# A change to a kernel

A Trainium2 kernel in Tile for eight cores. Each change is traced through the code before it is run; then its result is given, and at the end why.

## The inputs

From the reference program:

~~~python
D_MODEL = 2048
BATCH = 1
SEQ = 128
DEPTH = 1
DEC_BATCH = 1
DEC_SEQ = 512
PAST_LEN = 256
GRID_W = 64
HEAD_DIM = 128
ATTN_WIDTH = D_MODEL // 2
NA_HEADS = ATTN_WIDTH // HEAD_DIM
POOL_WIDTH = D_MODEL - ATTN_WIDTH
POOL_GROUPS = 4
POOL_GROUP_WIDTH = POOL_WIDTH // POOL_GROUPS
POOL_WINDOWS = (2, 4, 8, 16)
MIX_WIDTH = ATTN_WIDTH + POOL_WIDTH
IN_WIDTH = 3 * ATTN_WIDTH + POOL_WIDTH
WIN_R_MAX = 8
WIN_C = 16
STRIP_C = 2 * WIN_C
Q_BLOCK = 128
D_FF = ((8 * D_MODEL + 3 * 256 - 1) // (3 * 256)) * 256
EPS = 1e-6
NEG = -1e30
kernel_name = "hybrid_natten_poolmix_flow_step"
_drawn_inputs = setup_float32
def setup_float32(seed: int = 0) -> dict:
    key = jax.random.key(0)
    ks = jax.random.split(key, 24)
    f32 = jnp.float32
    def nrm(k, shape, scale):
        return jax.random.normal(k, shape, f32) * scale
    def gain(k, shape):
        return 1.0 + 0.05 * jax.random.normal(k, shape, f32)
    return {
        "x_prompt": nrm(ks[0], (BATCH, SEQ, D_MODEL), 1.0),
        "x_sample": nrm(ks[1], (DEC_BATCH, DEC_SEQ, D_MODEL), 1.0),
        "cache_k": nrm(ks[2], (DEC_BATCH, DEPTH, PAST_LEN, NA_HEADS, HEAD_DIM), 1.0),
        "cache_v": nrm(ks[3], (DEC_BATCH, DEPTH, PAST_LEN, NA_HEADS, HEAD_DIM), 1.0),
        "c": nrm(ks[4], (DEC_BATCH, D_MODEL), 1.0),
        "c_ctx": nrm(ks[5], (D_MODEL,), 1.0),
        "w_ada": nrm(ks[6], (DEPTH, D_MODEL, 6 * D_MODEL), 0.5 * D_MODEL ** -0.5),
        "b_ada": nrm(ks[7], (DEPTH, 6 * D_MODEL), 0.02),
        "norm1_g": gain(ks[8], (DEPTH, D_MODEL)),
        "w_in": nrm(ks[9], (DEPTH, D_MODEL, IN_WIDTH), D_MODEL ** -0.5),
        "q_norm_g": gain(ks[10], (DEPTH, HEAD_DIM)),
        "k_norm_g": gain(ks[11], (DEPTH, HEAD_DIM)),
        "rpb": nrm(ks[12], (DEPTH, NA_HEADS, 2 * WIN_R_MAX - 1, 2 * WIN_C - 1), 0.1),
        "w_pool": nrm(ks[13], (DEPTH, POOL_GROUPS, POOL_GROUP_WIDTH, POOL_GROUP_WIDTH), POOL_GROUP_WIDTH ** -0.5),
        "pool_scale": gain(ks[14], (DEPTH, POOL_WIDTH)),
        "out_norm_attn_g": gain(ks[15], (DEPTH, ATTN_WIDTH)),
        "out_norm_pool_g": gain(ks[16], (DEPTH, POOL_WIDTH)),
        "w_out": nrm(ks[17], (DEPTH, MIX_WIDTH, D_MODEL), MIX_WIDTH ** -0.5),
        "norm2_g": gain(ks[18], (DEPTH, D_MODEL)),
        "w_gate": nrm(ks[19], (DEPTH, D_MODEL, D_FF), D_MODEL ** -0.5),
        "w_up": nrm(ks[20], (DEPTH, D_MODEL, D_FF), D_MODEL ** -0.5),
        "w_down": nrm(ks[21], (DEPTH, D_FF, D_MODEL), D_FF ** -0.5),
    }
def setup_float32(seed=0):
    import zlib
    import numpy as np
    out = dict(_drawn_inputs(seed))
    spreads = {}
    factors = {'q_norm_g': 7.568,
     'rpb': 7.637,
     'pool_scale': 5.6,
     'out_norm_attn_g': 5.533,
     'out_norm_pool_g': 5.673,
     'norm2_g': 4.224}
    for name, (base, spread) in spreads.items():
        noise = np.random.default_rng([zlib.crc32(name.encode()), seed]).standard_normal(out[name].shape)
        drawn = base * np.exp(spread * noise) if base else spread * noise
        out[name] = __import__('jax').numpy.asarray(drawn.astype(out[name].dtype))
    for name, factor in factors.items():
        out[name] = (out[name] * factor).astype(out[name].dtype)
    return out
def setup_inputs():
    return {k: jnp.asarray(v).astype(jnp.bfloat16) for k, v in setup_float32(0).items()}
~~~

## The kernel

This version passes the check below.

~~~python
import numpy as np
import ml_dtypes
import concourse.bass as bass
import concourse.tile as tile
from concourse import mybir
BF = mybir.dt.bfloat16
F32 = mybir.dt.float32
AF = mybir.ActivationFunctionType
OP = mybir.AluOpType
AX = mybir.AxisListType
GROUPS = [list(range(8))]
EIGHT = ("core_a", "core_b", "hbm")
K = 1024
EPS = 1e-6
P2 = 48 * K
PH = 69 * K
P3 = 90 * K
P4 = 122 * K
P5 = 147 * K
KEYT = {0: [0, 1], 1: [0, 1, 2], 2: [1, 2, 3], 3: [2, 3]}
CHUNKS = ([4, 0, 1], [2, 3])
def input_shard_spec():
    return {
        "cache_k": (None, None, None, EIGHT, None),
        "cache_v": (None, None, None, EIGHT, None),
        "rpb": (None, EIGHT, None, None),
        "w_pool": (None, ("core_a", "core_b"), None, "hbm"),
        "pool_scale": (None, EIGHT),
        "out_norm_attn_g": (None, EIGHT),
        "out_norm_pool_g": (None, EIGHT),
        "w_out": (None, None, EIGHT),
        "norm2_g": (None, EIGHT),
        "w_gate": (None, None, EIGHT),
        "w_up": (None, None, EIGHT),
        "w_down": (None, None, EIGHT),
    }
def _bf(a):
    return np.ascontiguousarray(a).astype(ml_dtypes.bfloat16)
def _raw_pos():
    cb, r, c = np.meshgrid(np.arange(4), np.arange(8), np.arange(16), indexing="ij")
    return (r * 64 + cb * 16 + c).reshape(-1)
def _band(length, w):
    t = np.arange(length)
    lo = np.clip(t - w // 2, 0, length)
    hi = np.clip(t + w // 2, 0, length)
    m = np.zeros((length, length), np.float64)
    for i in range(length):
        m[lo[i]:hi[i], i] = 1.0 / (hi[i] - lo[i])
    return m - np.eye(length)
def _band_table():
    raw = _raw_pos()
    rows = []
    for core in range(8):
        w = (2, 4, 8, 16)[core // 2]
        s = _band(512, w)[np.ix_(raw, raw)].reshape(4, 128, 512)
        p = _band(128, w)
        rows.append(np.concatenate([s[0], s[1], s[2], s[3], p], axis=1))
    return _bf(np.stack(rows))
def _mask_tables():
    onehot = np.zeros((16, 128), np.float32)
    for q in range(128):
        onehot[q % 16, q] = 1.0
    mask = []
    for qb in range(4):
        for kt in KEYT[qb]:
            qc = qb * 16 + np.arange(16)[:, None]
            kc = kt * 16 + np.arange(16)[None, :]
            qs = np.clip(qc - 8, 0, 48)
            mask.append(np.where((kc >= qs) & (kc < qs + 16), 0.0, -1e30))
    return _bf(np.concatenate([onehot] + mask, axis=1))
def kernel(tc: tile.TileContext, ins: dict, outs: list) -> None:
    nc = tc.nc
    V, S, G, PE, SP = nc.vector, nc.scalar, nc.gpsimd, nc.tensor, nc.sync
    cc_np = np.zeros((128, 800), np.float32)
    cc_np[:, 0:128] = np.eye(128)
    cc_np[:, 128:256] = np.eye(128)[::-1]
    cc_np[0:16, 256:544] = _mask_tables().astype(np.float32)
    consts_np = _bf(cc_np)
    consts_np[:, 544:800] = np.ascontiguousarray(np.eye(128, dtype=np.float32)).view(ml_dtypes.bfloat16)
    consts = nc.inline_tensor(consts_np, name="c_all")
    band_c = nc.inline_tensor(_band_table(), name="c_band")
    zero_c = nc.inline_tensor(_bf(np.zeros((1, 512))), name="c_zero")
    rpb_pad = nc.dram_tensor("rpb_pad", [1, 512], BF)
    with (
        tc.sbuf_pool(name="arena", bufs=1) as ar,
        tc.sbuf_pool(name="keep", bufs=1) as kp,
        tc.psum_pool(name="psum", bufs=1) as pp,
    ):
        def at(off, shape, dt, name, bufs=1):
            return ar.tile(shape, dt, name=name, tag=name, offset=off, bufs=bufs)
        def small(shape, dt, name, bufs=1):
            return kp.tile(shape, dt, name=name, tag=name, bufs=bufs)
        def ps_big():
            return pp.tile([128, 1024], F32, name="ps_s", tag="s", bufs=2)
        def ps_po():
            return pp.tile([128, 512], F32, name="ps_po", tag="po", bufs=1)
        def ps_fill():
            return pp.tile([128, 512], F32, name="ps_fill", tag="fill", bufs=1)
        def ps_tp(shape=(128, 1024), dt=BF):
            return pp.tile(list(shape), dt, name="ps_tp", tag="tp", bufs=2)
        def gather(dst, src, stream):
            dst, src = dst.bitcast(F32), src.bitcast(F32)
            with tc.collective(replica_groups=GROUPS, shared_outs=[dst], sems=1, stream=stream) as cc:
                inc = cc.remote_dma_broadcast_einops(
                    dst, src, remote_sem=cc.sems[0], repeat="R p f -> S p R f")
                cc.wait_inc(cc.sems[0], inc, acquire=[dst])
                return cc.last_trigger
        S.preload_act_table_set("natural_log_exp_and_others")
        vecA = small([48, 128], BF, "vecA")
        SP.dma_start(vecA[0:16, :], ins["c"][:].rearrange("o (k p) -> (o k) p", p=128))
        SP.dma_start(vecA[16:32, :], ins["c_ctx"][:].rearrange("(k p) -> k p", p=128))
        cst = small([128, 800], BF, "cst")
        G.dma_start(cst[:], consts[:])
        ident = cst[:, 0:128]
        jrev = cst[:, 128:256]
        mk = cst[0:16, 256:544]
        identf = cst[:, 544:800].bitcast(F32)
        G.dma_start(vecA[32:48, :], ins["norm1_g"][:].rearrange("o (k p) -> (o k) p", p=128))
        pid = nc.partition_id()
        x80 = at(P4, [80, 2048], BF, "x80")
        SP.dma_start(x80[0:64, :], ins["x_sample"][0][bass.ds(pid * 64, 64), :])
        SP.dma_start(x80[64:80, :], ins["x_prompt"][0][bass.ds(pid * 16, 16), :])
        eps = small([128, 1], F32, "eps")
        V.memset(eps[:], EPS)
        onesf = small([128, 128], F32, "onesf")
        V.memset(onesf[:], 1.0)
        ones1 = small([128, 1], BF, "ones1")
        V.memset(ones1[:], 1.0)
        wada = ins["w_ada"][:].rearrange("o (k p) n -> (o p) k n", p=128)
        ada = {}
        def load_ada(j, parts=2):
            t = at(P3, [128, 16, 256], BF, "ada", bufs=4)
            ada[j] = t
            step = 16 // parts
            for h in range(parts):
                SP.dma_start(
                    t[:, h * step:(h + 1) * step, :],
                    wada[:, h * step:(h + 1) * step, bass.ds(pid * 256 + j * 2048, 256)],
                )
        load_ada(1)
        load_ada(0)
        rp = rpb_pad[:]
        S.dma_start(rp, zero_c[:])
        vecB = small([19, 128], BF, "vecB")
        G.dma_start(
            vecB[0:12, :],
            ins["b_ada"][:].rearrange("o (j r t p) -> (o j) r t p", j=6, r=8, t=2)[:, bass.ds(pid, 1), :, :],
        )
        G.dma_start(vecB[12:14, :], ins["norm2_g"][:].rearrange("o (t p) -> (o t) p", p=128))
        for i, n in enumerate(["out_norm_attn_g", "pool_scale", "out_norm_pool_g", "q_norm_g", "k_norm_g"]):
            G.dma_start(vecB[14 + i:15 + i, :], ins[n][:])
        winu = ins["w_in"][:].rearrange("o (k p) n -> (o p) k n", p=128)
        w_qkv = at(P2, [128, 16, 384], BF, "w_qkv")
        w_u = at(P2 + 12 * K, [128, 16, 256], BF, "w_u")
        winq = ins["w_in"][:].rearrange("o (k p) (j n) -> (o p) k j n", p=128, j=4)
        def load_qkv(h):
            for j in range(3):
                SP.dma_start(w_qkv[:, 4 * h:4 * h + 4, j * 128:(j + 1) * 128],
                             winq[:, 4 * h:4 * h + 4, j, bass.ds(pid * 128, 128)])
        def gate(ap):
            V.memset(ap, 0.0)
        load_qkv(0)
        SP.dma_start(rp[:, 16:16 + 465], ins["rpb"][:].rearrange("o h a b -> (o h) (a b)"))
        ptA = ps_tp((128, 48))
        PE.transpose(ptA[:, 0:32], vecA[0:32, :], cst[0:32, 0:32])
        cT = small([128, 48], F32, "cT")
        V.tensor_copy(cT[:, 0:32], ptA[:, 0:32])
        ce = small([128, 32], F32, "ce")
        V.tensor_scalar(ce[:], cT[:, 0:32], -80.0, None, OP.max)
        S.activation(ce[:], ce[:], AF.Exp, scale=-1.0)
        V.tensor_scalar(ce[:], ce[:], 1.0, None, OP.add)
        V.reciprocal(ce[:], ce[:])
        sc = small([128, 16, 2], BF, "sc")
        V.tensor_tensor(
            sc[:].rearrange("p k c -> p c k"),
            ce[:].rearrange("p (c k) -> p c k", c=2),
            cT[:, 0:32].rearrange("p (c k) -> p c k", c=2),
            OP.mult,
        )
        xn = at(P4 + 4 * K, [80, 2048], BF, "xn")
        r1 = small([80, 1], F32, "r1")
        S.activation(xn[:], x80[:], AF.Square, accum_out=r1[:])
        S.activation(r1[:], r1[:], AF.Ln, scale=1.0 / 2048, bias=eps[0:80, 0:1])
        S.activation(r1[:], r1[:], AF.Exp, scale=-0.5)
        V.tensor_scalar(xn[:], x80[:], r1[:, 0:1], None, OP.mult)
        payA = at(P4 + 8 * K, [128, 16, 48], BF, "payA")
        payB = at(P4 + 10 * K, [128, 16, 32], BF, "payB")
        for half in range(2):
            tp = ps_tp()
            for kk in range(8):
                k = half * 8 + kk
                PE.transpose(tp[:, kk * 80:(kk + 1) * 80], xn[:, k * 128:(k + 1) * 128], cst[0:80, 0:80])
            tv = tp[:, 0:640].rearrange("p (k f) -> p k f", f=80)
            ks = slice(half * 8, half * 8 + 8)
            V.tensor_copy(payA[:, ks, 0:32], tv[:, :, 0:32])
            S.activation(payA[:, ks, 32:48], tv[:, :, 64:80], AF.Copy)
            V.tensor_copy(payB[:, ks, :], tv[:, :, 32:64])
        hA = at(P4 + 11 * K, [128, 8, 768], BF, "hA")
        hB = at(P4, [128, 8, 512], BF, "hB")
        hM = at(PH, [128, 16, 640], BF, "hM")
        gather(hA[:], payA[:].rearrange("p k f -> p (k f)"), "xA")
        ptB = ps_tp((128, 68))
        PE.transpose(ptB[:, 0:19], vecB[:], cst[0:19, 0:19])
        PE.transpose(ptB[:, 20:68], vecA[:], cst[0:48, 0:48])
        vb = small([128, 19], F32, "vb")
        V.tensor_copy(vb[:], ptB[:, 0:19])
        V.tensor_copy(cT[:, 32:48], ptB[:, 52:68])
        qs = small([128, 1], F32, "qs")
        V.scalar_tensor_tensor(qs[:], vb[:, 17:18], 128.0 ** -0.5, vb[:, 18:19], OP.mult, OP.mult)
        psop = small([128, 1], F32, "psop")
        V.tensor_tensor(psop[:], vb[:, 15:16], vb[:, 16:17], OP.mult)
        adaS = small([128, 6, 2, 2], F32, "adaS")
        def ada_mm(j):
            for t in range(2):
                ps = ps_fill()
                for k in range(16):
                    PE.matmul(ps[:, 0:2], lhsT=ada[j][:, k, t * 128:(t + 1) * 128],
                              rhs=sc[:, k, :], start=k == 0, stop=k == 15)
                V.tensor_scalar(adaS[:, j, t, :], ps[:, 0:2], vb[:, 2 * j + t:2 * j + t + 1], None, OP.add)
        ada_mm(1)
        ada_mm(0)
        ev1 = small([128, 8, 8], F32, "ev1")
        gather(ev1[:], adaS[:, 0:2, :, :].rearrange("p j t c -> p (j t c)"), "e1")
        gather(hB[:], payB[:].rearrange("p k f -> p (k f)"), "xB")
        s1 = small([128, 2, 16], F32, "s1")
        for c in range(2):
            V.scalar_tensor_tensor(
                s1[:, c, :].rearrange("p (r t) -> p r t", t=2),
                ev1[:, :, 4 + c:8:2], 1.0,
                cT[:, 32:48].rearrange("p (r t) -> p r t", t=2), OP.add, OP.mult)
        gate(w_qkv[0:1, 4:16, 0:384:128])
        for h in range(1, 4):
            load_qkv(h)
        for h in range(2):
            SP.dma_start(
                w_u[:, 8 * h:8 * h + 8, :],
                winu[:, 8 * h:8 * h + 8, bass.ds((pid // 2) * 256 + 3072, 256)],
            )
        chunk = at(P5 + 27 * K, [128, 265], BF, "chunk")
        kgb = small([128, 128], BF, "kgb")
        kg_ap = ins["k_norm_g"][:]
        SP.dma_start(kgb[:], bass.AP(kg_ap.tensor, 0, [[0, 128], [1, 128]]))
        ck = at(P5 + 28 * K, [128, 2, 128], BF, "ck")
        SP.dma_start(ck[:], ins["cache_k"][:].rearrange("a b (t p) h d -> (a b p) t (h d)", p=128))
        cv = at(P5 + 28 * K + 512, [128, 2, 128], BF, "cv")
        SP.dma_start(cv[:], ins["cache_v"][:].rearrange("a b (t p) h d -> (a b p) t (h d)", p=128))
        SP.dma_start(chunk[:], bass.AP(rp.tensor, 0, [[31, 8], [1, 16], [1, 265]]))
        load_ada(2)
        load_ada(4)
        band = at(P5 + 8 * K, [128, 2176], BF, "band")
        SP.dma_start(band[:], band_c[:][bass.ds(pid, 1), :, :].rearrange("o p f -> (o p) f"))
        wp = small([128, 2, 128], BF, "wp")
        SP.dma_start(wp[:], ins["w_pool"][:].rearrange("a b (t p) e -> (a b p) t e", p=128))
        w_out = at(P5, [128, 16, 256], BF, "w_out")
        SP.dma_start(w_out[:], ins["w_out"][:].rearrange("o (k p) n -> (o p) k n", p=128))
        load_ada(3)
        xs = small([128, 5, 256], BF, "xs")
        xs_view = ins["x_sample"][0].rearrange("(r c) d -> r c d", c=64)
        for t in (4, 0, 1, 2, 3):
            if t == 4:
                SP.dma_start(xs[:, t, :], ins["x_prompt"][0][:, bass.ds(pid * 256, 256)])
            else:
                SP.dma_start(xs[:, t, :], xs_view[:, t * 16:(t + 1) * 16, bass.ds(pid * 256, 256)])
        hA4 = hA[:].rearrange("p r (k f) -> p r k f", f=48)
        hB4 = hB[:].rearrange("p r (k f) -> p r k f", f=32)
        def modulate(dst, src, k, cnd, eng):
            scl = s1[:, cnd, k:k + 1]
            sft = ev1[:, k // 2, (k % 2) * 2 + cnd:(k % 2) * 2 + cnd + 1]
            if eng is V:
                V.tensor_scalar(dst, src, scl, sft, OP.mult, OP.add)
            else:
                S.activation(dst, src, AF.Identity, scale=scl, bias=sft)
        def modulate_pair(src4, k, t0, eng):
            modulate(hM[:, k, t0 * 128:t0 * 128 + 256].rearrange("p (b r c) -> p b r c", b=2, c=16),
                     src4[:, :, k, 0:32].rearrange("p r (b c) -> p b r c", b=2), k, 0, eng)
        def hview(t, k):
            return hM[:, k, t * 128:(t + 1) * 128]
        qT = at(P5 + 20 * K, [128, 5, 128], BF, "qT")
        kT = at(P5 + 20 * K + 1280, [128, 5, 128], BF, "kT")
        vt = at(P5 + 20 * K + 2560, [128, 5, 128], BF, "vt")
        pay_p = small([128, 906], BF, "pay_p")
        def qkv_post(t, ps):
            junk = small([128, 128], BF, "junk", bufs=2)
            st = small([128, 2], F32, "st", bufs=2)
            S.activation(junk[:], ps[:, 0:128], AF.Square, accum_out=st[:, 0:1])
            S.activation(junk[:], ps[:, 128:256], AF.Square, accum_out=st[:, 1:2])
            S.activation(st[:], st[:], AF.Ln, scale=1.0 / 128, bias=eps[:, 0:1])
            S.activation(st[:], st[:], AF.Exp, scale=-0.5)
            qk = at(P5 + 24 * K, [128, 256], BF, "qk", bufs=2)
            V.tensor_scalar(qk[:, 0:128], ps[:, 0:128], st[:, 0:1], None, OP.mult)
            V.tensor_scalar(qk[:, 128:256], ps[:, 128:256], st[:, 1:2], None, OP.mult)
            S.activation(vt[:, t, :], ps[:, 256:384], AF.Copy)
            tp = ps_tp()
            PE.transpose(tp[:, 0:128], qk[:, 0:128], ident)
            PE.transpose(tp[:, 128:256], qk[:, 128:256], ident)
            V.tensor_copy(qT[:, t, :], tp[:, 0:128])
            V.tensor_scalar(kT[:, t, :], tp[:, 128:256], qs[:, 0:1], None, OP.mult)
            if t == 4:
                G.tensor_tensor(pay_p[:, 650:778], qk[:, 128:256], kgb[:], OP.mult)
                G.tensor_copy(pay_p[:, 778:906], vt[:, 4, :])
        pqs = ps_big()
        pq = {4: pqs[:, 0:512], 0: pqs[:, 512:1024], 1: ps_fill()}
        for k in range(16):
            modulate(hM[:, k, 512:640].rearrange("p (r c) -> p r c", c=16), hA4[:, :, k, 32:48], k, 1, S)
            modulate_pair(hA4, k, 0, V)
            for t in (4, 0, 1):
                PE.matmul(pq[t][:, 0:384], lhsT=hview(t, k), rhs=w_qkv[:, k, :], start=k == 0, stop=k == 15)
        for t in (4, 0, 1):
            qkv_post(t, pq[t])
        pqs = ps_big()
        pq = {2: pqs[:, 0:512], 3: pqs[:, 512:1024]}
        for k in range(16):
            modulate_pair(hB4, k, 2, V if k % 5 < 3 else S)
            for t in (2, 3):
                PE.matmul(pq[t][:, 0:384], lhsT=hview(t, k), rhs=w_qkv[:, k, :], start=k == 0, stop=k == 15)
        for t in (2, 3):
            qkv_post(t, pq[t])
        ckT = at(P5 + 29 * K, [128, 256], BF, "ckT")
        tpc = ps_tp()
        for i in range(2):
            PE.transpose(tpc[:, i * 128:(i + 1) * 128], ck[:, i, :], ident)
        V.tensor_scalar(ckT[:], tpc[:, 0:256], vb[:, 17:18], 128.0 ** -0.5, OP.mult, OP.mult)
        pay_a = [small([128, 390], BF, "pay_a0"), small([128, 260], BF, "pay_a1")]
        moff = {}
        o = 128
        for qb in range(4):
            moff[qb] = o
            o += 16 * len(KEYT[qb])
        def attention(t):
            ps = ps_big()
            if t == 4:
                nloc, n = 128, 128
                PE.matmul(ps[:, 0:128], lhsT=qT[:, 4, :], rhs=kT[:, 4, :], start=True, stop=True)
            else:
                kts = KEYT[t]
                nk = len(kts)
                nloc = nk * 128
                n = nloc + 256
                PE.matmul(ps[:, 0:nloc], lhsT=qT[:, t, :],
                          rhs=kT[:, kts[0]:kts[0] + nk, :], start=True, stop=False)
                b0 = 16 + (kts[0] - t) * 16
                c3 = chunk[:]
                bias_ap = bass.AP(c3.tensor, c3.offset + b0, [list(c3.ap[0]), [16, nk], [31, 8], [1, 16]])
                PE.matmul(ps[:, 0:nloc], lhsT=jrev, rhs=bias_ap, start=False, stop=False)
                m3 = mk
                mask_ap = bass.AP(m3.tensor, m3.offset + moff[t], [list(m3.ap[0]), [16, nk], [0, 8], [1, 16]])
                PE.matmul(ps[:, 0:nloc], lhsT=mk[:, 0:128], rhs=mask_ap, start=False, stop=True)
                if nk == 2:
                    PE.matmul(ps[:, nloc:nloc + 256], lhsT=qT[:, t, :], rhs=ckT[:], start=True, stop=True)
                else:
                    for i in range(2):
                        PE.matmul(ps[:, nloc + i * 128:nloc + (i + 1) * 128], lhsT=qT[:, t, :],
                                  rhs=ckT[:, i * 128:(i + 1) * 128], start=True, stop=True)
            nm = small([128, 2], F32, "nm", bufs=2)
            V.tensor_reduce(nm[:, 0:1], ps[:, 0:n], AX.X, OP.max, negate=True)
            p = at(P5 + 15 * K, [128, 640], BF, "p", bufs=2)
            S.activation(p[:, 0:n], ps[:, 0:n], AF.Exp, bias=nm[:, 0:1], accum_out=nm[:, 1:2])
            V.reciprocal(nm[:, 1:2], nm[:, 1:2])
            V.tensor_scalar(p[:, 0:n], p[:, 0:n], nm[:, 1:2], None, OP.mult)
            tp = ps_tp()
            nt = n // 128
            for i in range(nt):
                PE.transpose(tp[:, i * 128:(i + 1) * 128], p[:, i * 128:(i + 1) * 128], ident)
            pT = at(P5 + 17 * K + 512, [128, 640], BF, "pT", bufs=2)
            V.tensor_copy(pT[:, 0:n], tp[:, 0:n])
            po = ps_po()
            for i in range(nt):
                if i * 128 < nloc:
                    vv = vt[:, 4 if t == 4 else KEYT[t][i], :]
                else:
                    vv = cv[:, i - nloc // 128, :]
                PE.matmul(po[:, 0:128], lhsT=vv, rhs=pT[:, i * 128:(i + 1) * 128], start=i == 0, stop=i == nt - 1)
            ch = 0 if t in CHUNKS[0] else 1
            i = CHUNKS[ch].index(t)
            pay = pay_a[ch]
            S.activation(pay[:, i * 128:(i + 1) * 128], po[:, 0:128], AF.Copy, scale=vb[:, 14:15])
            sq = small([128, 128], BF, "sq", bufs=2)
            S.activation(sq[:], po[:, 0:128], AF.Square)
            pst = po[:, 256:512]
            PE.matmul(pst[:, 0:1], lhsT=sq[:], rhs=ones1[:], start=True, stop=True)
            so = len(CHUNKS[ch]) * 128 + 2 * i
            V.tensor_copy(pay[:, so:so + 2].bitcast(F32), pst[:, 0:1])
        eva = [at(P4 + 14 * K + 512, [128, 8, 390], BF, "eva0"), at(P4 + 20 * K + 768, [128, 8, 260], BF, "eva1")]
        evp = at(P4, [128, 8, 906], BF, "evp")
        for t in CHUNKS[0]:
            attention(t)
        gather(eva[0][:], pay_a[0][:], "e2a")
        for t in CHUNKS[1]:
            attention(t)
        gather(eva[1][:], pay_a[1][:], "e2b")
        ut = at(P5 + 12 * K + 512, [128, 5, 256], BF, "ut")
        for t in (4, 0, 1, 2, 3):
            ps = ps_fill()
            for k in range(16):
                PE.matmul(ps[:, 0:256], lhsT=hview(t, k), rhs=w_u[:, k, :], start=k == 0, stop=k == 15)
            S.activation(ut[:, t, :], ps[:, 0:256], AF.Copy)
        dT = at(PH, [128, 2, 640], BF, "dT")
        for c in range(2):
            ps = ps_big()
            for t in range(4):
                PE.matmul(ps[:, 0:512], lhsT=ut[:, t, c * 128:(c + 1) * 128],
                          rhs=band[:, t * 512:(t + 1) * 512], start=t == 0, stop=t == 3)
            PE.matmul(ps[:, 512:640], lhsT=ut[:, 4, c * 128:(c + 1) * 128], rhs=band[:, 2048:2176],
                      start=True, stop=True)
            V.tensor_copy(dT[:, c, :], ps[:, 0:640])
        ps = ps_big()
        for (a, b) in ((0, 512), (512, 640)):
            for c in range(2):
                PE.matmul(ps[:, a:b], lhsT=wp[:, c, :], rhs=dT[:, c, a:b], start=c == 0, stop=c == 1)
        sqp = at(P5 + 25 * K, [128, 640], BF, "sqp")
        S.activation(sqp[:], ps[:, 0:640], AF.Square, scale=vb[:, 15:16])
        V.tensor_scalar(pay_p[:, 0:640], ps[:, 0:640], psop[:, 0:1], None, OP.mult)
        pst = ps_fill()
        for t in range(5):
            PE.matmul(pst[:, t:t + 1], lhsT=sqp[:, t * 128:(t + 1) * 128], rhs=ones1[:], start=True, stop=True)
        V.tensor_copy(pay_p[:, 640:650].bitcast(F32), pst[:, 0:5])
        gather(evp[:], pay_p[:], "e2p")
        SP.dma_start(outs[2][0, 0].rearrange("t h d -> t (h d)"), evp[:, :, 650:778])
        SP.dma_start(outs[3][0, 0].rearrange("t h d -> t (h d)"), evp[:, :, 778:906])
        for j in (2, 4, 3):
            ada_mm(j)
        load_ada(5)
        ada_mm(5)
        rowg = small([128, 2, 2, 256], F32, "rowg")
        for gi, j in enumerate((2, 5)):
            for c in range(2):
                ps = ps_fill()
                for t in range(2):
                    dg = small([128, 128], F32, "dg", bufs=2)
                    V.tensor_scalar(dg[:], identf[:], adaS[:, j, t, c:c + 1], None, OP.mult)
                    PE.matmul(ps[:, t * 128:(t + 1) * 128], lhsT=onesf[:], rhs=dg[:], start=True, stop=True)
                S.activation(rowg[:, gi, c, :], ps[:, 0:256], AF.Copy)
        s2 = small([128, 2, 2], F32, "s2")
        for t in range(2):
            V.tensor_scalar(s2[:, t, :], adaS[:, 4, t, :], 1.0, vb[:, 12 + t:13 + t], OP.add, OP.mult)
        wg = at(0, [128, 16, 704], BF, "wg")
        wu = at(22 * K, [128, 16, 704], BF, "wu")
        gsrc = ins["w_gate"][:].rearrange("o (k p) n -> (o p) k n", p=128)
        usrc = ins["w_up"][:].rearrange("o (k p) n -> (o p) k n", p=128)
        for (a, b) in ((0, 256), (256, 512), (512, 704)):
            SP.dma_start(wg[:, :, a:b], gsrc[:, :, a:b])
            SP.dma_start(wu[:, :, a:b], usrc[:, :, a:b])
        wh = at(44 * K, [128, 16, 128], BF, "wh")
        G.tensor_copy(wh[:, :, 0:64], wg[:, :, 640:704])
        G.tensor_copy(wh[:, :, 64:128], wu[:, :, 640:704])
        wd = at(P3, [128, 8, 6, 256], BF, "wd")
        dsrc = ins["w_down"][:].rearrange("o (r f) n -> (o r) f n", r=8)
        for r in range(8):
            SP.dma_start(wd[:, r, 0:5, :], dsrc[r, 0:640, :].rearrange("(t p) n -> p t n", p=128))
        SP.dma_start(wd[0:64, :, 5, :], dsrc[:, 640:704, :].rearrange("r p n -> p r n"))
        x1 = small([128, 5, 256], F32, "x1")
        pay3 = [small([128, 778], BF, "pay3a"), small([128, 516], BF, "pay3b")]
        ev3 = [at(P2, [128, 8, 778], BF, "ev3a"), at(P2 + 12 * K + 512, [128, 8, 516], BF, "ev3b")]
        widths = (386, 256)
        for t in range(2):
            V.tensor_copy(pay3[0][:, t * 386 + 384:t * 386 + 386], adaS[:, 3, t, :])
        rP = small([128, 5], F32, "rP")
        V.tensor_reduce(rP[:], evp[:, :, 640:650].bitcast(F32).rearrange("p r t -> p t r"), AX.X, OP.add)
        S.activation(rP[:], rP[:], AF.Ln, scale=1.0 / 1024, bias=eps[:, 0:1])
        S.activation(rP[:], rP[:], AF.Exp, scale=-0.5)
        for ch, toks in enumerate(CHUNKS):
            nt = len(toks)
            W = widths[ch]
            rA = small([128, 3], F32, "rA", bufs=2)
            V.tensor_reduce(
                rA[:, 0:nt], eva[ch][:, :, nt * 128:nt * 130].bitcast(F32).rearrange("p r t -> p t r"),
                AX.X, OP.add)
            S.activation(rA[:, 0:nt], rA[:, 0:nt], AF.Ln, scale=1.0 / 1024, bias=eps[:, 0:1])
            S.activation(rA[:, 0:nt], rA[:, 0:nt], AF.Exp, scale=-0.5)
            ss2 = small([128, 3], F32, "ss2", bufs=2)
            for i, t in enumerate(toks):
                cnd = 1 if t == 4 else 0
                pa = ps_big()
                for r in range(8):
                    PE.matmul(pa[:, 0:256], lhsT=eva[ch][:, r, i * 128:(i + 1) * 128], rhs=w_out[:, r, :],
                              start=r == 0, stop=r == 7)
                for r in range(8):
                    PE.matmul(pa[:, 256:512], lhsT=evp[:, r, t * 128:(t + 1) * 128], rhs=w_out[:, 8 + r, :],
                              start=r == 0, stop=r == 7)
                ta = small([128, 256], F32, "ta", bufs=2)
                S.activation(ta[:], pa[:, 0:256], AF.Copy, scale=rA[:, i:i + 1])
                V.scalar_tensor_tensor(ta[:], pa[:, 256:512], rP[:, t:t + 1], ta[:], OP.mult, OP.add)
                V.tensor_tensor(ta[:], ta[:], rowg[:, 0, cnd, :], OP.mult)
                V.tensor_tensor(x1[:, t, :], ta[:], xs[:, t, :], OP.add)
                x1b = small([128, 256], BF, "x1b", bufs=2)
                S.activation(x1b[:], x1[:, t, :], AF.Copy)
                junk2 = small([128, 256], BF, "junk2", bufs=2)
                S.activation(junk2[:], x1[:, t, :], AF.Square, accum_out=ss2[:, i:i + 1])
                tp = ps_tp()
                for dt_ in range(2):
                    PE.transpose(tp[:, dt_ * 128:(dt_ + 1) * 128], x1b[:, dt_ * 128:(dt_ + 1) * 128], ident)
                for dt_ in range(2):
                    V.tensor_scalar(pay3[ch][:, dt_ * W + i * 128:dt_ * W + (i + 1) * 128],
                                    tp[:, dt_ * 128:(dt_ + 1) * 128], s2[:, dt_, cnd:cnd + 1], None, OP.mult)
            V.tensor_copy(pay3[ch][:, 2 * W:2 * W + 2 * nt].bitcast(F32), ss2[:, 0:nt])
            gather(ev3[ch][:], pay3[ch][:], "e3%d" % ch)
        aw = [at(P5 + 19 * K, [128, 6, 384], BF, "awA"), at(P5 + 24 * K, [128, 6, 256], BF, "awB")]
        arv = [
            [at(PH, [128, 8, 3, 384], BF, "arA0"), at(P5, [128, 8, 3, 384], BF, "arA1")],
            [at(P4, [128, 8, 3, 256], BF, "arB0"), at(P4 + 12 * K + 256, [128, 8, 3, 256], BF, "arB1")],
        ]
        bgu = small([128, 6, 2, 2], F32, "bgu")
        FT = ([0, 1, 2], [3, 4, 5])
        for ch, toks in enumerate(CHUNKS):
            nt = len(toks)
            W = widths[ch]
            n = nt * 128
            G.memset(aw[ch][64:128, 5, :], 0.0)
            r2 = small([128, 3], F32, "r2", bufs=2)
            V.tensor_reduce(
                r2[:, 0:nt], ev3[ch][:, :, 2 * W:2 * W + 2 * nt].bitcast(F32).rearrange("p r t -> p t r"),
                AX.X, OP.add)
            S.activation(r2[:, 0:nt], r2[:, 0:nt], AF.Ln, scale=1.0 / 2048, bias=eps[:, 0:1])
            S.activation(r2[:, 0:nt], r2[:, 0:nt], AF.Exp, scale=-0.5)
            pr = ps_po()
            for i in range(nt):
                dg = small([128, 128], F32, "dg", bufs=2)
                V.tensor_scalar(dg[:], identf[:], r2[:, i:i + 1], None, OP.mult)
                PE.matmul(pr[:, i * 128:(i + 1) * 128], lhsT=onesf[:], rhs=dg[:], start=True, stop=True)
            rb = at(P5 + 27 * K, [128, 384], F32, "rb", bufs=2)
            S.activation(rb[:, 0:n], pr[:, 0:n], AF.Copy)
            for grp in range(2):
                for slot, ft in enumerate(FT[grp]):
                    ps = ps_big()
                    m = 64 if ft == 5 else 128
                    if ft == 5:
                        for k in range(16):
                            PE.matmul(ps[:, 0:W], lhsT=wh[:, k, :],
                                      rhs=ev3[ch][:, k // 2, (k % 2) * W:(k % 2) * W + W],
                                      start=k == 0, stop=k == 15)
                        gp, up = ps[0:64, 0:512], ps[64:128, 0:512]
                        rbu = rb[64:128, :]
                    else:
                        for (wt, o2) in ((wg, 0), (wu, 512)):
                            for k in range(16):
                                PE.matmul(ps[:, o2:o2 + W], lhsT=wt[:, k, ft * 128:(ft + 1) * 128],
                                          rhs=ev3[ch][:, k // 2, (k % 2) * W:(k % 2) * W + W],
                                          start=k == 0, stop=k == 15)
                        gp, up = ps[:, 0:512], ps[:, 512:1024]
                        rbu = rb
                    if ch == 0:
                        V.tensor_copy(bgu[0:m, ft, 0, :], gp[:, 384:386])
                        V.tensor_copy(bgu[0:m, ft, 1, :], up[:, 384:386])
                    g1 = at(P3 + 24 * K, [128, 384], F32, "g1", bufs=2)
                    u1 = at(P3 + 27 * K, [128, 384], F32, "u1", bufs=2)
                    sg = at(P3 + 30 * K, [128, 384], BF, "sg", bufs=2)
                    V.tensor_tensor(g1[0:m, 0:n], gp[:, 0:n], rb[0:m, 0:n], OP.mult)
                    V.tensor_tensor(u1[0:m, 0:n], up[:, 0:n], rbu[:, 0:n], OP.mult)
                    spans = ((0, 128, 1), (128, 384, 0)) if ch == 0 else ((0, 256, 0),)
                    for (a, b, cnd) in spans:
                        S.activation(sg[0:m, a:b], g1[0:m, a:b], AF.Silu, bias=bgu[0:m, ft, 0, cnd:cnd + 1])
                        V.scalar_tensor_tensor(
                            aw[ch][0:m, ft, a:b],
                            u1[0:m, a:b], bgu[0:m, ft, 1, cnd:cnd + 1], sg[0:m, a:b], OP.add, OP.mult)
                dst = arv[ch][grp]
                gather(dst[:].rearrange("p r t f -> p r (t f)"),
                       aw[ch][:, 3 * grp:3 * grp + 3, :].rearrange("p t f -> p (t f)"), "e4%d%d" % (ch, grp))
        ys_view = outs[1][0].rearrange("(r c) d -> r c d", c=64)
        for ch, toks in enumerate(CHUNKS):
            for i, t in enumerate(toks):
                cnd = 1 if t == 4 else 0
                pd = ps_po() if i % 2 == 0 else ps_fill()
                j = 0
                for grp in range(2):
                    for slot, ft in enumerate(FT[grp]):
                        m = 64 if ft == 5 else 128
                        for r in range(8):
                            PE.matmul(pd[:, 0:256], lhsT=arv[ch][grp][0:m, r, slot, i * 128:(i + 1) * 128],
                                      rhs=wd[0:m, r, ft, :], start=j == 0, stop=j == 47)
                            j += 1
                ty = small([128, 256], F32, "ta", bufs=2)
                V.tensor_tensor(ty[:], pd[:, 0:256], rowg[:, 1, cnd, :], OP.mult)
                fo = small([128, 256], BF, "fo", bufs=2)
                V.tensor_tensor(fo[:], ty[:], x1[:, t, :], OP.add)
                fin = at((ch * 3 + i) * 4 * K, [128, 8, 256], BF, "fin%d" % t)
                gather(fin[:], fo[:], "e5%d" % t)
                if t == 4:
                    SP.dma_start(outs[0][0], fin[:].rearrange("p r f -> p (r f)"))
                else:
                    SP.dma_start(ys_view[:, t * 16:(t + 1) * 16, :], fin[:].rearrange("p r f -> p (r f)"))
~~~

## The check

Each version is built for the chip and then run in the instruction-level simulator with its race detector on. The run must end, and the outputs must be finite and agree with the reference within bounds. A version can fail by a data race, a semaphore race, a deadlock, NaN or inf, wrong values, a read of memory that it has not written, or a refusal by the build. The simulator fills memory that was never written with NaN and refuses most reads of bytes that still belong to an earlier tile. Tile gives a tile its slot at its first write; tiles of one tag take their slots in the order in which the code first writes them, while other ready work may be reordered; a deadlock over slots is found when the kernel is built. The race detector takes semaphore waits and drains, with what follows from them, as order. Queue order serves between TensorE's matmuls and transposes, except in the row-tile case below; on another engine it does not order a compute instruction's write after an earlier compute instruction's read, whatever the distance. It also counts as data races, when nothing orders them, two engines on one PSUM bank and 32-partition quadrant, reads included; two matmuls from different row tiles of one tiling mode into one bank and quadrant; and two Pool instructions in which different Q7 cores both read or both write the same 16 partitions, the cores being counted from each operand's start partition. A wait on an engine's compute instruction covers its earlier compute instructions. Most reads of SBUF or PSUM bytes last written under another tensor's name are refused, padding included.

## Change 1, to the kernel above

~~~diff
--- before.py
+++ after.py
@@ -107,8 +107,8 @@
                 return cc.last_trigger
         S.preload_act_table_set("natural_log_exp_and_others")
         vecA = small([48, 128], BF, "vecA")
-        SP.dma_start(vecA[0:16, :], ins["c"][:].rearrange("o (k p) -> (o k) p", p=128))
-        SP.dma_start(vecA[16:32, :], ins["c_ctx"][:].rearrange("(k p) -> k p", p=128))
+        S.dma_start(vecA[0:16, :], ins["c"][:].rearrange("o (k p) -> (o k) p", p=128))
+        S.dma_start(vecA[16:32, :], ins["c_ctx"][:].rearrange("(k p) -> k p", p=128))
         cst = small([128, 800], BF, "cst")
         G.dma_start(cst[:], consts[:])
         ident = cst[:, 0:128]
@@ -140,15 +140,16 @@
         load_ada(1)
         load_ada(0)
         rp = rpb_pad[:]
-        S.dma_start(rp, zero_c[:])
-        vecB = small([19, 128], BF, "vecB")
+        G.dma_start(rp, zero_c[:])
+        vecB = small([12, 128], BF, "vecB")
+        vecC = small([7, 128], BF, "vecC")
         G.dma_start(
             vecB[0:12, :],
             ins["b_ada"][:].rearrange("o (j r t p) -> (o j) r t p", j=6, r=8, t=2)[:, bass.ds(pid, 1), :, :],
         )
-        G.dma_start(vecB[12:14, :], ins["norm2_g"][:].rearrange("o (t p) -> (o t) p", p=128))
+        G.dma_start(vecC[0:2, :], ins["norm2_g"][:].rearrange("o (t p) -> (o t) p", p=128))
         for i, n in enumerate(["out_norm_attn_g", "pool_scale", "out_norm_pool_g", "q_norm_g", "k_norm_g"]):
-            G.dma_start(vecB[14 + i:15 + i, :], ins[n][:])
+            G.dma_start(vecC[2 + i:3 + i, :], ins[n][:])
         winu = ins["w_in"][:].rearrange("o (k p) n -> (o p) k n", p=128)
         w_qkv = at(P2, [128, 16, 384], BF, "w_qkv")
         w_u = at(P2 + 12 * K, [128, 16, 256], BF, "w_u")
@@ -157,8 +158,8 @@
             for j in range(3):
                 SP.dma_start(w_qkv[:, 4 * h:4 * h + 4, j * 128:(j + 1) * 128],
                              winq[:, 4 * h:4 * h + 4, j, bass.ds(pid * 128, 128)])
-        def gate(ap):
-            V.memset(ap, 0.0)
+        def gate(ap, src):
+            V.tensor_copy(ap, src.unsqueeze(2).to_broadcast(list(ap.shape)) if len(ap.shape) == 3 else src)
         load_qkv(0)
         SP.dma_start(rp[:, 16:16 + 465], ins["rpb"][:].rearrange("o h a b -> (o h) (a b)"))
         ptA = ps_tp((128, 48))
@@ -183,8 +184,9 @@
         S.activation(r1[:], r1[:], AF.Ln, scale=1.0 / 2048, bias=eps[0:80, 0:1])
         S.activation(r1[:], r1[:], AF.Exp, scale=-0.5)
         V.tensor_scalar(xn[:], x80[:], r1[:, 0:1], None, OP.mult)
-        payA = at(P4 + 8 * K, [128, 16, 48], BF, "payA")
-        payB = at(P4 + 10 * K, [128, 16, 32], BF, "payB")
+        payA = at(P4 + 10 * K + 768, [128, 16, 48], BF, "payA")
+        payB = at(P4 + 9 * K + 512, [128, 514], BF, "payB")
+        payBv = payB[:, 0:512].rearrange("p (k f) -> p k f", f=32)
         for half in range(2):
             tp = ps_tp()
             for kk in range(8):
@@ -194,41 +196,49 @@
             ks = slice(half * 8, half * 8 + 8)
             V.tensor_copy(payA[:, ks, 0:32], tv[:, :, 0:32])
             S.activation(payA[:, ks, 32:48], tv[:, :, 64:80], AF.Copy)
-            V.tensor_copy(payB[:, ks, :], tv[:, :, 32:64])
-        hA = at(P4 + 11 * K, [128, 8, 768], BF, "hA")
-        hB = at(P4, [128, 8, 512], BF, "hB")
+            V.tensor_copy(payBv[:, ks, :], tv[:, :, 32:64])
+        hA = at(P4 + 12 * K, [128, 8, 768], BF, "hA")
+        hB = at(P4, [128, 8, 514], BF, "hB")
         hM = at(PH, [128, 16, 640], BF, "hM")
         gather(hA[:], payA[:].rearrange("p k f -> p (k f)"), "xA")
-        ptB = ps_tp((128, 68))
-        PE.transpose(ptB[:, 0:19], vecB[:], cst[0:19, 0:19])
-        PE.transpose(ptB[:, 20:68], vecA[:], cst[0:48, 0:48])
+        ptB = ps_tp((128, 64))
+        PE.transpose(ptB[:, 0:12], vecB[:], cst[0:12, 0:12])
+        PE.transpose(ptB[:, 16:64], vecA[:], cst[0:48, 0:48])
         vb = small([128, 19], F32, "vb")
-        V.tensor_copy(vb[:], ptB[:, 0:19])
-        V.tensor_copy(cT[:, 32:48], ptB[:, 52:68])
+        V.tensor_copy(vb[:, 0:12], ptB[:, 0:12])
+        V.tensor_copy(cT[:, 32:48], ptB[:, 48:64])
+        adaS = small([128, 6, 2, 2], F32, "adaS")
+        def ada_mm(*js):
+            ps = ps_fill()
+            for j in js:
+                for t in range(2):
+                    for k in range(16):
+                        PE.matmul(ps[:, 4 * j + 2 * t:4 * j + 2 * t + 2], lhsT=ada[j][:, k, t * 128:(t + 1) * 128],
+                                  rhs=sc[:, k, :], start=k == 0, stop=k == 15)
+            a, n = min(js), len(js)
+            V.tensor_tensor(
+                adaS[:, a:a + n, :, :].rearrange("p j t c -> p (j t) c"),
+                ps[:, 4 * a:4 * (a + n)].rearrange("p (q c) -> p q c", c=2),
+                vb[:, 2 * a:2 * (a + n)].unsqueeze(2).to_broadcast([128, 2 * n, 2]), OP.add)
+        ada_mm(1, 0)
+        ev1 = small([128, 8, 8], F32, "ev1")
+        gather(ev1[:], adaS[:, 0:2, :, :].rearrange("p j t c -> p (j t c)"), "e1")
+        V.tensor_copy(payB[:, 512:514], ev1[:, 0, 0:2])
+        gather(hB[:], payB[:], "xB")
+        ptC = ps_tp((128, 8))
+        PE.transpose(ptC[:, 0:7], vecC[:], cst[0:7, 0:7])
+        V.tensor_copy(vb[:, 12:19], ptC[:, 0:7])
         qs = small([128, 1], F32, "qs")
         V.scalar_tensor_tensor(qs[:], vb[:, 17:18], 128.0 ** -0.5, vb[:, 18:19], OP.mult, OP.mult)
         psop = small([128, 1], F32, "psop")
         V.tensor_tensor(psop[:], vb[:, 15:16], vb[:, 16:17], OP.mult)
-        adaS = small([128, 6, 2, 2], F32, "adaS")
-        def ada_mm(j):
-            for t in range(2):
-                ps = ps_fill()
-                for k in range(16):
-                    PE.matmul(ps[:, 0:2], lhsT=ada[j][:, k, t * 128:(t + 1) * 128],
-                              rhs=sc[:, k, :], start=k == 0, stop=k == 15)
-                V.tensor_scalar(adaS[:, j, t, :], ps[:, 0:2], vb[:, 2 * j + t:2 * j + t + 1], None, OP.add)
-        ada_mm(1)
-        ada_mm(0)
-        ev1 = small([128, 8, 8], F32, "ev1")
-        gather(ev1[:], adaS[:, 0:2, :, :].rearrange("p j t c -> p (j t c)"), "e1")
-        gather(hB[:], payB[:].rearrange("p k f -> p (k f)"), "xB")
         s1 = small([128, 2, 16], F32, "s1")
         for c in range(2):
             V.scalar_tensor_tensor(
                 s1[:, c, :].rearrange("p (r t) -> p r t", t=2),
                 ev1[:, :, 4 + c:8:2], 1.0,
                 cT[:, 32:48].rearrange("p (r t) -> p r t", t=2), OP.add, OP.mult)
-        gate(w_qkv[0:1, 4:16, 0:384:128])
+        gate(w_qkv[0:1, 4:16, 0:384:128], adaS[0:1, 0, 0, 0:1])
         for h in range(1, 4):
             load_qkv(h)
         for h in range(2):
@@ -262,7 +272,7 @@
             else:
                 SP.dma_start(xs[:, t, :], xs_view[:, t * 16:(t + 1) * 16, bass.ds(pid * 256, 256)])
         hA4 = hA[:].rearrange("p r (k f) -> p r k f", f=48)
-        hB4 = hB[:].rearrange("p r (k f) -> p r k f", f=32)
+        hB4 = hB[:, :, 0:512].rearrange("p r (k f) -> p r k f", f=32)
         def modulate(dst, src, k, cnd, eng):
             scl = s1[:, cnd, k:k + 1]
             sft = ev1[:, k // 2, (k % 2) * 2 + cnd:(k % 2) * 2 + cnd + 1]
~~~

### Trace

1. The hunks in order.
- The `c` and `c_ctx` loads into `vecA` move from `SP` to `S`.
- The zero fill of `rp` moves from `S` to `G`. `vecB` shrinks to 12 rows, and the other 7 rows become `vecC`.
- `gate` becomes a broadcast `tensor_copy` from a source.
- `payA` moves to P4+10K+768. `payB` moves to P4+9K+512, becomes [128, 514] and is written through `payBv`.
- `hA` moves to P4+12K, and `hB` grows to [128, 8, 514].
- `ptB` is repacked to 64 columns, `vb` is filled in two parts, and `ptC` (tag "tp") is new.
- `ada_mm` takes several j and uses one "fill" bank. Two columns of `payB` come from `ev1`. `gate` gets `adaS` as its source, and `hB4` slices 0:512.

2. Do the moved loads still cover their bytes? `vecA[0:16]` and `[16:32]` are written from `S`, and `[32:48]` from `G`. Together they make the 48 rows that `PE.transpose(ptB[:, 16:64], vecA[:], ...)` reads. The loads are plain copies, which the Trainium skill's DMA page allows from ACT as from SP. The fill `G.dma_start(rp, zero_c[:])` is still written before `SP.dma_start(rp[:, 16:16 + 465], ...)`, and both name `rpb_pad`, so Tile's access history sees a write after a write. That closes.

3. Are the small vectors complete? `vecB[0:12, :]` takes 6·2 = 12 rows. `vecC[0:2]` takes `norm2_g`, and i = 0..4 fills rows 2..6, so all 7 rows are written. `ptB[:, 0:12]` goes to `vb[:, 0:12]`. `vecA` row 32 lands in `ptB` column 16+32 = 48, and `cT[:, 32:48]` reads 48:64, as it should. `ptC[:, 0:7]` goes to `vb[:, 12:19]`: `norm2_g` at 12 and 13, `out_norm_attn_g` at 14, `q_norm_g` at 17, `k_norm_g` at 18. `qs` and `psop` are now formed after that copy. The odd transpose of 7 zeroes one extra half-word, column 7, which lies inside the 8 columns of `ptC`. No stale index remains here.

4. Does the new gate have legal shapes? The target `w_qkv[0:1, 4:16, 0:384:128]` is [1, 12, 3]. The source `adaS[0:1, 0, 0, 0:1]` is [1, 1]; unsqueezed it is [1, 1, 1], broadcast to [1, 12, 3]. Both start at partition 0 in SBUF. `adaS[:, 0]` is written by `ada_mm(1, 0)`, which now comes earlier. `load_qkv(1..3)` then overwrites every gated byte: k 4:16, with j·128 inside each j slice. The zero or non-zero value therefore does not matter.

5. Does sharing one bank among four groups in `ada_mm(1, 0)` lose sums? j=1 uses columns 4:6 and 6:8, and j=0 uses 0:2 and 2:4. Each group runs its 16 matmuls to the end before the next `start`. The PSUM page of the Trainium skill says `first_mm` clears bits and not data, so finished columns survive. The evacuation takes a = 0, n = 2: out [128, 4, 2], `ps[:, 0:8]` as [128, 4, 2], and `vb[:, 0:4]` broadcast to the same shape. It has one PSUM input, as VectorE requires. For j = 2 later, columns 8:12 and `vb[:, 4:6]` agree; for j = 5, columns 20:24 and `vb[:, 10:12]` agree.

6. Is the wider `payB` filled? Columns 0:512 come through `payBv` over both halves, and 512:514 from `ev1[:, 0, 0:2]` after the e1 gather. As F32 the row is 257 words on both sides, and `hB4` drops the tail. `hB` is 8·514·2 = 8224 bytes, P4+0 to P4+8224. It overlaps `x80` (0..4096) and `xn` (4096..8192), whose last readers (`V.tensor_scalar(xn...)` and the transposes) do not depend on `hB`. `payB` starts at 9·1024+512 = 9728, clear of `hB`.

7. Do the moved payloads keep clear of `hA`? `payB` ends at 9728 + 1028 = 10756. `payA` starts at 10·1024+768 = 11008 and holds 16·48·2 = 1536 bytes, so it ends at 12544. `hA` starts at 12·1024 = 12288. Bytes 12288..12544 of each partition belong to both: 256 bytes shared. Before the change `payA` ended at 9728 and `hA` began at 11264, with no common byte.

8. What does that overlap do? The first write to `hA` is `gather(hA[:], payA[:]..., "xA")`, the remote broadcast with `dst` = `hA` and `src` = `payA`. A tile takes its space at its first write, so `hA` needs `payA` released from the shared bytes. `payA` is released only after all its accessors, and its last accessor is that same gather, reading it as source. No other instruction ends `payA` earlier: the copies into `payA[:, ks, ...]` only write it. So the gather must run before `hA` can have its space, and `hA` must have its space before the gather can run. Reordering other ready work does not help, because both ends are the one instruction.

9. Remaining places: `hA` ends at 12288 + 12288 = 24576, below P5 at P4+25600. `eva0` (14848..21088), `eva1` (21248..25408) and `evp` (0..14496) start after the modulate loops have read `hA` and `hB`, so these later reuses have an order that can be met.

10. Weighing: the vector split, the gate, the merged bank and the wider `payB` all trace clean. The 256-byte overlap between the source and the destination of gather "xA" is independent of schedule, and it is a cycle over arena space that is found while building. Were the overlap let through, received data would land on payload still being sent, but the wait for release comes first. The forecast is a deadlock at build.

Verdict before the run: it deadlocks (chance of passing: 4 in 100).

### Result

The version deadlocked.

~~~text
concourse.bass_interp.DeadlockException: Deadlock detected!
Tile hA_191 (needed by I-195, InstRemoteDMABroadcastHostgenTriggerAnt from kernel.py::103) is waiting for a slot of tag 'hA' (without tag= or offset=, a tile's tag is its name) of pool 'arena' (bufs=1); live tiles on the bytes of that tag's free slots: payA_165.
Tile ev3a_1031 (needed by I-1139, InstRemoteDMABroadcastHostgenTriggerAnt from kernel.py::103) is waiting for a slot of tag 'ev3a' (without tag= or offset=, a tile's tag is its name) of pool 'arena' (bufs=1); live tiles on the bytes of that tag's free slots: w_qkv_142, w_u_143.
Tile ev3b_1032 (needed by I-1212, InstRemoteDMABroadcastHostgenTriggerAnt from kernel.py::103) is waiting for a slot of tag 'ev3b' (without tag= or offset=, a tile's tag is its name) of pool 'arena' (bufs=1); live tiles on the bytes of that tag's free slots: w_u_143.
Tile wd_1018 (needed by I-1019, InstDMACopy from kernel.py::459) is waiting for a slot of tag 'wd' (without tag= or offset=, a tile's tag is its name) of pool 'arena' (bufs=1); live tiles on the bytes of that tag's free slots: ada_314, ada_317, ada_326.
If tiles on the same bytes must be live at the same time, give one of them other bytes, for example with offset= or a larger ring window.
Core 0, ins I-197, InstRemoteDMABroadcastHostgenTriggerAnt from kernel.py::104 deadlocked waiting for instruction I-195, InstRemoteDMABroadcastHostgenTriggerAnt from kernel.py::103 to complete in instruction I-197
Core 0, ins I-198, InstRemoteWaitInc from kernel.py::106 deadlocked waiting for instruction I-197, InstRemoteDMABroadcastHostgenTriggerAnt from kernel.py::104 to complete in instruction I-198
Core 0, ins I-198, InstRemoteWaitInc from kernel.py::106 deadlocked waiting for instruction I-195, InstRemoteDMABroadcastHostgenTriggerAnt from kernel.py::103 to start in instruction I-198
[cut]
~~~

## Trying a fix

Steps 7 and 8 already found this: `hA_191`, needed by I-195, waits on `payA_165`, that gather's own source. Moving `hA` set it off. Starting `hA` at P4+12544 supplies disjoint bytes; the 1532 bytes between `payB` and the old `hA` cannot hold `payA`'s 1536.

~~~diff
--- before.py
+++ after.py
@@ -198,5 +198,5 @@
             S.activation(payA[:, ks, 32:48], tv[:, :, 64:80], AF.Copy)
             V.tensor_copy(payBv[:, ks, :], tv[:, :, 32:64])
-        hA = at(P4 + 12 * K, [128, 8, 768], BF, "hA")
+        hA = at(P4 + 12 * K + 256, [128, 8, 768], BF, "hA")
         hB = at(P4, [128, 8, 514], BF, "hB")
         hM = at(PH, [128, 16, 640], BF, "hM")
~~~

`payA` ends at 12544, where `hA` now begins; `hA` ends at 24832, below P5 at 25600. The same span is used later by `arB1`, and the later overlaps with `eva0`, `eva1` and `evp` still follow the last reads of `hA`. The other slot waits in the message likely followed from the first. The remaining risk is a race or wrong value that the build deadlock hid, in the merged bank or the gate; both trace clean, so a pass is likely. Chance of passing: 88 in 100.

The patched version passed the check.

The simulator pass confirms that disjoint bytes remove the cycle; the patched version was not run on a chip. The patch cures the fault and gives up nothing of the change. "Moving `hA` set it off" is false: that move alone, up from 11264, stays clear of the former `payA`, which ended at 9728. The move of `payA` to 11008..12544 set it off. The other hunks passed together; none was tested alone.

## Why change 1 failed

The rule is that tiles on the same bytes cannot be live together, and that a tile takes its slot at its first write; the first half comes from the message and the second from the check. Two instructions of the gather close the cycle, not one. The broadcast that reads `payA` waits for the instruction of the `with tc.collective(...)` line, and that instruction waits for the bytes of `hA`. Before the change, `payA` ended at 9728 and `hA` began at 11264; `payB` held bytes 10240..11264 between them, and no two of the three shared a byte.

On a chip. The build stops while the instructions are being ordered, so no program exists and nothing reaches a chip.

The trace in hindsight. The forecast was right. Step 7 holds: it found the overlap by adding bytes. Step 8 rightly made it a cycle, but one detail of it is false: it says that both ends are the one instruction. The message shows two: I-195, from the `with tc.collective(...)` line, needs the slot of `hA`, and I-197, the broadcast that reads `payA`, waits for I-195. The cycle stands all the same. The patched version keeps the `vecC` split, the shared bank of `ada_mm`, the new `gate` source and the wider `payB`, and changes only the start of `hA`. Steps 2 to 6, which closed those places, are thus supported by its simulator pass.

To carry over. When a change moves a gather's source or destination to a hand-set offset, work out the start and the end in bytes of both, and check that neither span runs into the other. A source and destination of one gather that share even a few bytes can never both have their slots.
